# Weight-chunk buffers, matmul order in the feature-major block, the rsqrt refinement, and spacing of interleaved tasks

A Trainium2 kernel in Tile, reviewed for correctness before it was run.

## The reference

~~~python
import jax, jax.numpy as jnp
from jax import lax
import numpy as np
D_MODEL = 2048
BATCH = 1
SEQ = 256
DEPTH = 1
CHUNK = 64
Q_BLOCK = 128
EPS = 1e-6
MIX_WIDTH = D_MODEL
N_GROUPS = 4
GROUP_WIDTH = MIX_WIDTH // N_GROUPS
CONV_WIDTH = 3
POOL_WINDOWS = (2, 4, 8, 16)
POOL_GROUP_DIM = GROUP_WIDTH // len(POOL_WINDOWS)
GLA_HEADS = 4
GLA_VALUE_DIM = GROUP_WIDTH // GLA_HEADS
GLA_KEY_DIM = GLA_VALUE_DIM // 2
GLA_RANK = 16
GLA_TAU = 16.0
FOX_HEADS = 4
FOX_HEAD_DIM = GROUP_WIDTH // FOX_HEADS
FOX_GATE_BIAS = 3.0
D_FF = -(-8 * D_MODEL // (3 * 256)) * 256
IN_SPLITS = (
    GROUP_WIDTH, GROUP_WIDTH, GROUP_WIDTH,
    GROUP_WIDTH,
    GLA_HEADS * GLA_KEY_DIM, GLA_HEADS * GLA_KEY_DIM, GROUP_WIDTH, GROUP_WIDTH, GLA_RANK,
    GROUP_WIDTH, GROUP_WIDTH, GROUP_WIDTH, FOX_HEADS,
)
IN_COLS = sum(IN_SPLITS)
kernel_name = 'hybrid_conv_pool_gla_fox_trunk'
def _split_points():
    pts, acc = [], 0
    for s in IN_SPLITS[:-1]:
        acc += s
        pts.append(acc)
    return pts
def rmsnorm(x, g):
    xf = x.astype(jnp.float32)
    y = xf * lax.rsqrt(jnp.mean(xf * xf, axis=-1, keepdims=True) + EPS)
    return (y * g.astype(jnp.float32)).astype(x.dtype)
def short_gated_conv(b_gate, c_gate, h, conv_w):
    u = c_gate * h
    y = lax.conv_general_dilated(u, conv_w.astype(u.dtype), window_strides=(1,),
                                 padding=[(CONV_WIDTH - 1, 0)],
                                 dimension_numbers=('NWC', 'WIO', 'NWC'),
                                 feature_group_count=u.shape[-1])
    return b_gate * y
def multiscale_pool(p, pool_w, pool_scale):
    Bn, S, G = p.shape
    P = POOL_WINDOWS[-1]
    pg = p.astype(jnp.float32).reshape(Bn, S, len(POOL_WINDOWS), POOL_GROUP_DIM)
    cs = jnp.cumsum(jnp.pad(pg, ((0, 0), (P + 1, 0), (0, 0), (0, 0))), axis=1)
    t = jnp.arange(S, dtype=jnp.float32)
    diffs = []
    for gi, w in enumerate(POOL_WINDOWS):
        wsum = cs[:, P + 1:P + 1 + S, gi] - cs[:, P + 1 - w:P + 1 - w + S, gi]
        count = jnp.minimum(t + 1.0, float(w))[:, None]
        diffs.append(wsum / count - pg[:, :, gi])
    d = jnp.stack(diffs, axis=2)
    y = jnp.einsum('bsgc,gcd->bsgd', d, pool_w.astype(jnp.float32))
    return (y.reshape(Bn, S, G) * pool_scale.astype(jnp.float32)).astype(p.dtype)
def gated_linear_attention(q, k, v, g, a_low, w_decay, b_decay, out_g):
    Bn, S, _ = q.shape
    H, K, V = GLA_HEADS, GLA_KEY_DIM, GLA_VALUE_DIM
    N = S // CHUNK
    f32 = jnp.float32
    def chunks(t, d):
        return t.astype(f32).reshape(Bn, N, CHUNK, H, d).transpose(1, 0, 2, 3, 4)
    log_a = jax.nn.log_sigmoid((a_low @ w_decay + b_decay).astype(f32)) / GLA_TAU
    cum = jnp.cumsum(chunks(log_a, K), axis=2)
    qs = chunks(q, K) * (K ** -0.5)
    ks = chunks(k, K)
    vs = chunks(v, V)
    def step(state, inp):
        qc, kc, vc, cc = inp
        decay = jnp.exp(-jnp.abs(cc[:, :, None] - cc[:, None, :]))
        scores = jnp.einsum('bthk,btshk,bshk->bhts', qc, decay, kc)
        o_intra = jnp.einsum('bhts,bshv->bthv', scores, vc)
        o_inter = jnp.einsum('bthk,bhkv->bthv', qc * jnp.exp(cc), state)
        last = cc[:, -1]
        k_dec = kc * jnp.exp(last[:, None] - cc)
        state = state * jnp.exp(last)[..., None] + jnp.einsum('bshk,bshv->bhkv', k_dec, vc)
        return state, o_intra + o_inter
    state0 = jnp.zeros((Bn, H, K, V), f32)
    _, o = lax.scan(step, state0, (qs, ks, vs, cum))
    o = o.transpose(1, 0, 2, 3, 4).reshape(Bn, S, H, V)
    o = rmsnorm(o, out_g) * jax.nn.silu(g.astype(f32)).reshape(Bn, S, H, V)
    return o.reshape(Bn, S, H * V).astype(q.dtype)
def forgetting_attention(q, k, v, f_logit, q_g, k_g, b_f):
    Bn, S, _ = q.shape
    H, Dh = FOX_HEADS, FOX_HEAD_DIM
    q = rmsnorm(q.reshape(Bn, S, H, Dh), q_g)
    k = rmsnorm(k.reshape(Bn, S, H, Dh), k_g)
    v = v.reshape(Bn, S, H, Dh)
    log_f = jax.nn.log_sigmoid((f_logit + b_f).astype(jnp.float32))
    F = jnp.cumsum(log_f, axis=1).transpose(0, 2, 1)
    n_blk = S // Q_BLOCK
    q_blocks = q.reshape(Bn, n_blk, Q_BLOCK, H, Dh).transpose(1, 0, 2, 3, 4)
    F_blocks = F.reshape(Bn, H, n_blk, Q_BLOCK).transpose(2, 0, 1, 3)
    key_pos = jnp.arange(S)
    scale = Dh ** -0.5
    def attend_block(args):
        q_blk, F_blk, blk = args
        logits = jnp.einsum('bqhd,bshd->bhqs', q_blk, k).astype(jnp.float32) * scale
        logits = logits + F_blk[..., :, None] - F[..., None, :]
        q_pos = blk * Q_BLOCK + jnp.arange(Q_BLOCK)
        logits = jnp.where(key_pos[None, :] <= q_pos[:, None], logits, -jnp.inf)
        p = jax.nn.softmax(logits, axis=-1).astype(v.dtype)
        return jnp.einsum('bhqs,bshd->bqhd', p, v)
    out = lax.map(attend_block, (q_blocks, F_blocks, jnp.arange(n_blk)))
    return out.transpose(1, 0, 2, 3, 4).reshape(Bn, S, H * Dh)
def hybrid_mixer(u, w_in, conv_w, pool_w, pool_scale, gla_w_decay, gla_b_decay, gla_out_g,
                 fox_q_g, fox_k_g, fox_b_f, w_out):
    z = u @ w_in
    (cb, cc, ch, pu, gq, gk, gv, gg, ga, fq, fk, fv, ff) = jnp.split(z, _split_points(), axis=-1)
    y_a = short_gated_conv(cb, cc, ch, conv_w)
    y_b = multiscale_pool(pu, pool_w, pool_scale)
    y_c = gated_linear_attention(gq, gk, gv, gg, ga, gla_w_decay, gla_b_decay, gla_out_g)
    y_d = forgetting_attention(fq, fk, fv, ff, fox_q_g, fox_k_g, fox_b_f)
    y = jnp.concatenate([y_a.astype(u.dtype), y_b.astype(u.dtype),
                         y_c.astype(u.dtype), y_d.astype(u.dtype)], axis=-1)
    return y @ w_out
def swiglu_ffn(u, w_gate, w_up, w_down):
    return (jax.nn.silu(u @ w_gate) * (u @ w_up)) @ w_down
def setup_inputs(seed: int = 0) -> dict:
    key = jax.random.key(seed)
    ks = jax.random.split(key, 17)
    f32 = jnp.float32
    def nrm(k, shape, scale):
        return jax.random.normal(k, shape, f32) * scale
    G = GROUP_WIDTH
    return {
        'x': nrm(ks[0], (BATCH, SEQ, D_MODEL), 1.0),
        'norm_mix_g': 1.0 + nrm(ks[1], (DEPTH, D_MODEL), 0.02),
        'w_in': nrm(ks[2], (DEPTH, D_MODEL, IN_COLS), D_MODEL ** -0.5),
        'conv_w': nrm(ks[3], (DEPTH, CONV_WIDTH, 1, G), CONV_WIDTH ** -0.5),
        'pool_w': nrm(ks[4], (DEPTH, len(POOL_WINDOWS), POOL_GROUP_DIM, POOL_GROUP_DIM), POOL_GROUP_DIM ** -0.5),
        'pool_scale': 1.0 + nrm(ks[5], (DEPTH, G), 0.02),
        'gla_w_decay': nrm(ks[6], (DEPTH, GLA_RANK, GLA_HEADS * GLA_KEY_DIM), GLA_RANK ** -0.5),
        'gla_b_decay': nrm(ks[7], (DEPTH, GLA_HEADS * GLA_KEY_DIM), 0.1),
        'gla_out_g': 1.0 + nrm(ks[8], (DEPTH, GLA_VALUE_DIM), 0.02),
        'fox_q_g': 1.0 + nrm(ks[9], (DEPTH, FOX_HEAD_DIM), 0.02),
        'fox_k_g': 1.0 + nrm(ks[10], (DEPTH, FOX_HEAD_DIM), 0.02),
        'fox_b_f': FOX_GATE_BIAS + nrm(ks[11], (DEPTH, FOX_HEADS), 0.1),
        'w_out': nrm(ks[12], (DEPTH, MIX_WIDTH, D_MODEL), MIX_WIDTH ** -0.5),
        'norm_ffn_g': 1.0 + nrm(ks[13], (DEPTH, D_MODEL), 0.02),
        'w_gate': nrm(ks[14], (DEPTH, D_MODEL, D_FF), D_MODEL ** -0.5),
        'w_up': nrm(ks[15], (DEPTH, D_MODEL, D_FF), D_MODEL ** -0.5),
        'w_down': nrm(ks[16], (DEPTH, D_FF, D_MODEL), D_FF ** -0.5),
    }
def reference(x, norm_mix_g, w_in, conv_w, pool_w, pool_scale, gla_w_decay, gla_b_decay, gla_out_g,
              fox_q_g, fox_k_g, fox_b_f, w_out, norm_ffn_g, w_gate, w_up, w_down):
    h = x
    for l in range(DEPTH):
        u = rmsnorm(h, norm_mix_g[l])
        h = h + hybrid_mixer(u, w_in[l], conv_w[l], pool_w[l], pool_scale[l], gla_w_decay[l],
                             gla_b_decay[l], gla_out_g[l], fox_q_g[l], fox_k_g[l], fox_b_f[l], w_out[l])
        u = rmsnorm(h, norm_ffn_g[l])
        h = h + swiglu_ffn(u, w_gate[l], w_up[l], w_down[l])
    return h
_first_inputs = setup_inputs
def setup_inputs(seed=0):
    import zlib
    import numpy as np
    out = dict(_first_inputs(seed))
    spreads = {}
    factors = {'norm_mix_g': 2.677,
     'pool_scale': 28.028,
     'gla_b_decay': 5.38,
     'gla_out_g': 35.257,
     'fox_q_g': 30.065,
     'fox_k_g': 29.697,
     'fox_b_f': 64.0,
     'norm_ffn_g': 12.544}
    for name, (base, spread) in spreads.items():
        noise = np.random.default_rng([zlib.crc32(name.encode()), seed]).standard_normal(out[name].shape)
        drawn = base * np.exp(spread * noise) if base else spread * noise
        out[name] = __import__('jax').numpy.asarray(drawn.astype(out[name].dtype))
    for name, factor in factors.items():
        out[name] = (out[name] * factor).astype(out[name].dtype)
    return out
_narrow_inputs = setup_inputs
def setup_inputs(seed=0):
    out = dict(_narrow_inputs(seed))
    wider = {'pool_scale': 3.25, 'gla_out_g': 3.27, 'fox_q_g': 8.54, 'fox_k_g': 8.66}
    for name, times in wider.items():
        mean = out[name].mean()
        out[name] = (mean + times * (out[name] - mean)).astype(out[name].dtype)
    return out
_drawn_inputs = setup_inputs
def setup_inputs(seed=0):
    import zlib
    import numpy as np
    out = dict(_drawn_inputs(seed))
    spreads = {}
    factors = {}
    for name, (base, spread) in spreads.items():
        noise = np.random.default_rng([zlib.crc32(name.encode()), seed]).standard_normal(out[name].shape)
        drawn = base * np.exp(spread * noise) if base else spread * noise
        out[name] = __import__('jax').numpy.asarray(drawn.astype(out[name].dtype))
    for name, factor in factors.items():
        out[name] = (out[name] * factor).astype(out[name].dtype)
    return out
~~~

## The kernel before

This version passed the check below.

~~~python
from contextlib import ExitStack
import numpy as np
import concourse.bass as bass
import concourse.tile as tile
from concourse import mybir
from concourse._compat import with_exitstack
F32 = mybir.dt.float32
BF16 = mybir.dt.bfloat16
F32R = mybir.dt.float32r
U8 = mybir.dt.uint8
AF = mybir.ActivationFunctionType
ALU = mybir.AluOpType
AX = mybir.AxisListType
P = 128
T = 256
D = 2048
KT = D // P
FF = 5632
FT = FF // P
EPS = 1e-6
LOOK = 3
AHEAD = 200
WARM = 10
LEVELS = (32, 16, 8, 4, 2, 1)
CB, CC, CH, PU = 0, 512, 1024, 1536
GQ, GK, GV, GG, GA = 2048, 2304, 2560, 3072, 3584
FQ, FK, FV, FGATE = 3600, 4112, 4624, 5136
P_G1, P_G2, P_CONV, P_PSC, P_BDEC, P_OUTG, P_FQG, P_FKG, P_BF = 0, 16, 32, 44, 48, 50, 51, 52, 53
NPAR = 54
C_ID, C_ONE, C_CAUS, C_RST, C_CNT, NCON = 0, 128, 384, 640, 896, 960
def shape_constants():
    c = np.zeros((P, NCON), np.float32)
    i = np.arange(P)
    s, t = i[:, None], i[None, :]
    c[:, C_ID:C_ID + P] = s == t
    c[:, C_ONE:C_ONE + T] = 1.0
    c[:, C_CAUS + P:C_CAUS + T] = np.where(t <= s, 0.0, -1e30)
    c[:, C_RST:C_RST + T] = (np.arange(T) % 64) != 0
    for g in range(4):
        n = 2 << g
        c[:, C_CNT + 16 * g:C_CNT + 16 * (g + 1)] = np.float32(1.0) / np.minimum(np.arange(16) + 1, n).astype(np.float32)
    m = [(s // (2 * h) == t // (2 * h)) & (s // h != t // h) for h in LEVELS]
    m.append((s < 64) & (t >= 64))
    return c, np.stack(m, axis=1).astype(np.float32)
@with_exitstack
def trunk_kernel(ctx: ExitStack, tc: tile.TileContext, a, out):
    nc = tc.nc
    V, S, PE = nc.vector, nc.scalar, nc.tensor
    keep = ctx.enter_context(tc.tile_pool(name="keep", bufs=1))
    wpool = ctx.enter_context(tc.tile_pool(name="wpool", bufs=4))
    ev = ctx.enter_context(tc.tile_pool(name="ev", bufs=2))
    psA = ctx.enter_context(tc.tile_pool(name="psA", bufs=6, space=bass.MemoryType.PSUM))
    psM = ctx.enter_context(tc.tile_pool(name="psM", bufs=2, space=bass.MemoryType.PSUM))
    def acc():
        return psA.tile([P, 512], F32, name="acc")
    def misc():
        return psM.tile([P, 512], F32, name="misc")
    xT = keep.tile([P, KT, T], F32, name="xT")
    u = keep.tile([P, KT, 2, T], F32R, name="u")
    rb = keep.tile([P, T], F32, name="rb")
    con = keep.tile([P, NCON], F32, name="con")
    par = keep.tile([P, NPAR], F32, name="par")
    rcol = keep.tile([P, 2], F32, name="rcol")
    mixer = ExitStack()
    mx = mixer.enter_context(tc.tile_pool(name="mx", bufs=1))
    k4 = mixer.enter_context(tc.tile_pool(name="k4", bufs=7))
    k2 = mixer.enter_context(tc.tile_pool(name="k2", bufs=2))
    y = mx.tile([P, KT, 2, T], F32R, name="y")
    msk = mx.tile([P, 7, P], U8, name="msk")
    wdec = mx.tile([16, T], F32, name="wdec")
    poolw = mx.tile([P, 4, P], F32, name="poolw")
    wsm = y[:, 0:4].rearrange("p a b t -> p (a b t)").rearrange("p (k c) -> p k c", k=KT)
    wsm_raw = k2.tile([P, KT, 20], F32, name="wsm_raw", tag="ar", bufs=2)
    ident = con[:, C_ID:C_ID + P]
    ones = con[:, C_ONE:C_ONE + P]
    staged = {}
    issued = [0]
    total = a["wall"].shape[0]
    def stage_through(n, ahead=AHEAD, parts=1):
        while issued[0] <= min(n, total - 1):
            i = issued[0]
            raw = wpool.tile([P, 1024], F32, name="raw", bufs=4)
            hi = wpool.tile([P, 1024], F32R, name="hi")
            lo = wpool.tile([P, 1024], F32R, name="lo")
            with tc.high_priority(offset=ahead):
                for q in range(parts):
                    c = slice(q * 1024 // parts, (q + 1) * 1024 // parts)
                    nc.sync.dma_start(out=raw[:, c], in_=a["wall"][i][:, c])
                    S.copy(out=hi[:, c], in_=raw[:, c])
                    V.tensor_tensor(out=lo[:, c], in0=raw[:, c], in1=hi[:, c].bitcast(F32), op=ALU.subtract)
            staged[i] = (hi, lo)
            issued[0] += 1
    tasks, others = [], []
    used = [0]
    def side(n, queue=tasks):
        while n > 0 and queue:
            try:
                next(queue[0])
                n -= 1
            except StopIteration:
                queue.pop(0)
    def next_chunk():
        i = used[0]
        used[0] += 1
        stage_through(i + LOOK)
        return staged.pop(i)
    def block_fm(rhs, order, steps=0, tail=False):
        b = [acc(), acc()]
        n = len(order)
        for c0 in range(0, n, 4):
            hi, lo = next_chunk()
            hi = hi.rearrange("p (k c) -> p k c", k=4)
            lo = lo.rearrange("p (k c) -> p k c", k=4)
            for kk in range(4):
                k = order[c0 + kk]
                first, last = c0 + kk == 0, c0 + kk == n - 1
                if tail:
                    continue
                for m in range(2):
                    cs = slice(m * P, (m + 1) * P)
                    def whole():
                        PE.matmul(b[m], lhsT=hi[:, kk, cs], rhs=rhs[:, k], start=first, stop=last)
                    def rest():
                        PE.matmul(b[m][:, T:], lhsT=lo[:, kk, cs], rhs=rhs[:, k, 0], start=False, stop=False,
                                  skip_group_check=True)
                    for f in (whole, rest) if first else (rest, whole):
                        f()
            if tail:
                turns = [(kk, m) for kk in range(4) for m in range(2)]
                if c0 + 4 == n:
                    turns = [(kk, m) for m in range(2) for kk in range(4)]
                for kk, m in turns:
                    k = order[c0 + kk]
                    cs = slice(m * P, (m + 1) * P)
                    o = b[m][:, :T]
                    PE.matmul(o, lhsT=hi[:, kk, cs], rhs=rhs[:, k, 0], start=c0 + kk == 0, stop=False)
                    PE.matmul(o, lhsT=hi[:, kk, cs], rhs=rhs[:, k, 1], start=False, stop=False)
                    PE.matmul(o, lhsT=lo[:, kk, cs], rhs=rhs[:, k, 0], start=False, stop=c0 + kk == n - 1)
            side(steps)
            side(1, others)
        return b
    def block_lead():
        banks = [acc(), acc()]
        for c in range(KT // 2):
            hi, lo = [v.rearrange("p (k c) -> p k c", k=2) for v in next_chunk()]
            for kk in range(2):
                k = 2 * c + kk
                for part, h in ((hi, 0), (hi, 1), (lo, 0)):
                    for m in range(4):
                        PE.matmul(banks[m // 2][:, (m % 2) * T:(m % 2 + 1) * T], lhsT=part[:, kk, m * P:(m + 1) * P],
                                  rhs=u[:, k, h], start=k == 0 and m % 2 == 0 and part is hi and h == 0,
                                  stop=k == KT - 1 and part is lo, skip_group_check=True)
            if c > 2:
                side(1)
        return [b.rearrange("p (m t) -> p m t", m=2) for b in banks]
    def block_tm(steps=0):
        b = [acc(), acc()]
        for c0 in range(0, KT, 2):
            hi, lo = next_chunk()
            hi = hi.rearrange("p (k c) -> p k c", k=2)
            lo = lo.rearrange("p (k c) -> p k c", k=2)
            for kk in range(2):
                k = c0 + kk
                for t in range(2):
                    ts = slice(t * P, (t + 1) * P)
                    PE.matmul(b[t], lhsT=u[:, k, 0, ts], rhs=hi[:, kk], start=k == 0, stop=False)
                    PE.matmul(b[t], lhsT=u[:, k, 1, ts], rhs=hi[:, kk], start=False, stop=False)
                    PE.matmul(b[t], lhsT=u[:, k, 0, ts], rhs=lo[:, kk], start=False, stop=k == KT - 1)
            side(steps)
            side(1, others)
        return b
    def halves(bank):
        t1 = ev.tile([P, T], F32, name="t1")
        S.copy(out=t1, in_=bank[:, T:])
        t2 = ev.tile([P, T], F32, name="t2")
        V.tensor_tensor(out=t2, in0=bank[:, :T], in1=t1, op=ALU.add)
        return t2
    def split_into(dst, src):
        S.copy(out=dst[:, 0], in_=src)
        V.tensor_tensor(out=dst[:, 1], in0=src, in1=dst[:, 0].bitcast(F32), op=ALU.subtract)
    def split_scaled(dst, src, scale):
        S.activation(out=dst[:, 0], in_=src, func=AF.Copy, scale=scale)
        V.scalar_tensor_tensor(out=dst[:, 1], in0=src, scalar=scale, in1=dst[:, 0].bitcast(F32),
                               op0=ALU.mult, op1=ALU.subtract)
    def rsqrt_of(dst, src, pool, mul, n):
        w = pool.tile([P, 64 if pool is ev else 3 * n], F32, name=f"rs{n}")
        v, r, q = [w[:, i * n:(i + 1) * n] for i in range(3)]
        V.tensor_scalar(out=v, in0=src, scalar1=mul, scalar2=EPS, op0=ALU.mult, op1=ALU.add)
        S.activation(out=r, in_=v, func=AF.Sqrt)
        V.reciprocal(out=r, in_=r)
        V.tensor_tensor(out=q, in0=r, in1=r, op=ALU.mult)
        V.tensor_tensor(out=q, in0=q, in1=v, op=ALU.mult)
        V.tensor_scalar(out=q, in0=q, scalar1=-0.5, scalar2=1.5, op0=ALU.mult, op1=ALU.add)
        V.tensor_tensor(out=dst, in0=r, in1=q, op=ALU.mult)
    def token_rstd(sq):
        ps = misc()
        for t in range(2):
            PE.matmul(ps[:, t:t + 1], lhsT=sq[:, t * P:(t + 1) * P], rhs=con[:, C_ONE:C_ONE + 1], start=True, stop=True)
        rsqrt_of(rcol, ps[:, 0:2], ev, 1.0 / D, 2)
        yield
        yield
        ps2 = misc()
        for t in range(2):
            dg = ev.tile([P, P], F32, name="dg")
            V.tensor_scalar(out=dg, in0=ident, scalar1=rcol[:, t:t + 1], scalar2=None, op0=ALU.mult)
            PE.matmul(ps2[:, t * P:(t + 1) * P], lhsT=ones, rhs=dg, start=True, stop=True)
        S.copy(out=rb, in_=ps2[:, :T])
        yield
    first = tc.high_priority(offset=1000)
    first.__enter__()
    idle = k2.tile([P, 512], BF16, name="idle", tag="ee", bufs=1)
    V.memset(idle, 0.0)
    S.copy(out=rcol, in_=idle[:, 0:2])
    warm = misc()
    for i in range(WARM):
        PE.matmul(warm, lhsT=idle[:, 0:P], rhs=idle, start=True, stop=True)
    def split_u(k):
        g = par[:, P_G1 + k:P_G1 + k + 1]
        S.activation(out=u[:, k, 0], in_=xT[:, k], func=AF.Copy, scale=g)
        V.scalar_tensor_tensor(out=u[:, k, 1], in0=xT[:, k], scalar=g, in1=u[:, k, 0].bitcast(F32),
                               op0=ALU.mult, op1=ALU.subtract)
    nc.scalar.dma_start(out=par, in_=a["par"])
    V.memset(wsm.bitcast(F32), 0.0)
    for j in range(KT // 2):
        for ks in (slice(0, 1), slice(1, 2)) if j == 0 else (slice(2 * j, 2 * j + 2),):
            nc.sync.dma_start(out=xT[:, ks], in_=a["xT"][:, ks])
            if ks.start == 0:
                stage_through(0, 0, 2)
            for k in range(ks.start, ks.stop):
                split_u(k)
        stage_through(j, 0, 2)
    nc.sync.dma_start(out=wsm_raw, in_=a["wsm"])
    stage_through(8, 0)
    nc.sync.dma_start(out=con, in_=a["con"])
    first.__exit__(None, None, None)
    nc.sync.dma_start(out=wdec, in_=a["wdec"])
    sq = mx.tile([P, T], F32, name="sq")
    bs = acc()
    def first_norm():
        for j in range(4):
            part = k4.tile([P, 4, T], F32, name="sqp", tag="k4")
            S.activation(out=part, in_=xT[:, 4 * j:4 * j + 4], func=AF.Square)
            if j == 0:
                total_sq = part
            else:
                V.tensor_tensor(out=total_sq, in0=total_sq, in1=part, op=ALU.add)
            yield
        half = total_sq[:, 0:2]
        V.tensor_tensor(out=half, in0=half, in1=total_sq[:, 2:4], op=ALU.add)
        V.tensor_tensor(out=sq, in0=half[:, 0], in1=half[:, 1], op=ALU.add)
    def split_small():
        for c, w, s0 in ((0, 16, 0), (32, 4, 16)):
            S.copy(out=wsm[:, :, c:c + w], in_=wsm_raw[:, :, s0:s0 + w])
            V.tensor_tensor(out=wsm[:, :, 64 + c:64 + c + w], in0=wsm_raw[:, :, s0:s0 + w],
                            in1=wsm[:, :, c:c + w].bitcast(F32), op=ALU.subtract)
    def log_sigmoid(m, e, part, shape):
        S.activation(out=e, in_=e, func=AF.Exp, scale=-1.0)
        yield
        z = k2.tile(shape, F32, name="lsz", tag="qe", bufs=2)[part]
        V.tensor_scalar(out=z, in0=e, scalar1=2.0, scalar2=None, op0=ALU.add)
        w = k2.tile(shape, F32, name="lsw", tag="ke", bufs=2)[part]
        V.reciprocal(out=w, in_=z)
        yield
        yield
        yield
        yield
        V.tensor_tensor(out=z, in0=e, in1=w, op=ALU.mult)
        V.tensor_tensor(out=w, in0=z, in1=z, op=ALU.mult)
        yield
        V.tensor_scalar(out=e, in0=w, scalar1=1.0 / 13, scalar2=None, op0=ALU.mult)
        for c in (11, 9, 7, 5, 3):
            V.scalar_tensor_tensor(out=e, in0=e, scalar=1.0 / c, in1=w, op0=ALU.add, op1=ALU.mult)
            yield
        V.scalar_tensor_tensor(out=e, in0=e, scalar=1.0, in1=z, op0=ALU.add, op1=ALU.mult)
        V.scalar_tensor_tensor(out=m, in0=e, scalar=-2.0, in1=m, op0=ALU.mult, op1=ALU.add)
        yield
    gqT = k2.tile([P, 2, T], F32, name="gqT", bufs=1)
    gkT = k2.tile([P, 2, T], F32, name="gkT", bufs=1)
    cum = k2.tile([P, 2, T], F32, name="cum", bufs=1)
    pt = [k2.tile([P, 4, P], F32, name=f"pt{i}", bufs=1) for i in range(3)]
    fmin = mx.tile([36, T], F32, name="fmin")
    fe = fcum = mx.tile([36, T], F32, name="fe")
    fhl = [mx.tile([36, T], F32R, name=f"fhl{i}") for i in range(2)]
    sel = mx.tile([36, 512], F32R, name="sel")
    fcol = mx.tile([P, 2, 4], F32, name="fcol")
    fsel = slice(32, 36)
    def gates():
        t1 = k2.tile([36, 512], F32, name="sm1", tag="qe", bufs=2)
        S.copy(out=t1, in_=bs[64:100])
        t2 = k2.tile([36, 512], F32, name="sm2", tag="ke", bufs=2)
        V.tensor_tensor(out=t2, in0=bs[0:36], in1=t1, op=ALU.add)
        z = k2.tile([36, T], F32, name="smz", tag="qe", bufs=2)
        V.tensor_tensor(out=z, in0=t2[:, :T], in1=t2[:, T:], op=ALU.add)
        V.tensor_tensor(out=z, in0=z, in1=rb[0:36], op=ALU.mult)
        yield
        fs = slice(32, 36)
        bf = par[fs, P_BF:P_BF + 1]
        V.tensor_scalar(out=fmin[fs], in0=z[fs], scalar1=bf, scalar2=0.0, op0=ALU.add, op1=ALU.min)
        S.activation(out=fe[fs], in_=z[fs], func=AF.Abs, bias=bf)
        ps = misc()
        for f in range(2):
            PE.matmul(ps[:, f * T:(f + 1) * T], lhsT=wdec[:, f * P:(f + 1) * P], rhs=z[0:16], start=True, stop=True)
        m = k2.tile([P, 2, T], F32, name="gm", tag="ar", bufs=2)
        e = k2.tile([P, 2, T], F32, name="ge", tag="ee", bufs=1)
        for f in range(2):
            bd = par[:, P_BDEC + f:P_BDEC + f + 1]
            pf = ps[:, f * T:(f + 1) * T]
            V.tensor_scalar(out=m[:, f], in0=pf, scalar1=bd, scalar2=0.0, op0=ALU.add, op1=ALU.min)
            S.activation(out=e[:, f], in_=pf, func=AF.Abs, bias=bd)
        yield
        yield from log_sigmoid(m, e, slice(0, P), [P, 2, T])
        for f in range(2):
            V.tensor_tensor_scan(out=cum[:, f], data0=con[:, C_RST:C_RST + T], data1=m[:, f], initial=0.0,
                                 op0=ALU.mult, op1=ALU.add)
        yield
    def forget():
        fs = slice(32, 36)
        yield from log_sigmoid(fmin[fs], fe[fs], fs, [36, T])
        V.tensor_tensor_scan(out=fcum[fs], data0=con[fs, C_ONE:C_ONE + T], data1=fmin[fs], initial=0.0,
                             op0=ALU.mult, op1=ALU.add)
        V.tensor_scalar(out=sel[fs].rearrange("p (h q) -> p h q", h=4),
                        in0=ident[fs, 32:36, None].broadcast_to([4, 4, P]), scalar1=-1.0, scalar2=None, op0=ALU.mult)
        V.tensor_copy(out=fhl[0][fs], in_=fcum[fs])
        V.tensor_tensor(out=fhl[1][fs], in0=fcum[fs], in1=fhl[0][fs].bitcast(F32), op=ALU.subtract)
        yield
        yield
        ps = misc()
        for t in range(2):
            PE.transpose(out=ps[:, t * 4:t * 4 + 4], in_=fcum[fs, t * P:(t + 1) * P], identity=ident[fs, 32:36])
        V.tensor_copy(out=fcol.rearrange("p t h -> p (t h)"), in_=ps[:, 0:8])
        yield
    def scores(qe, ke, pairs):
        banks = [misc(), misc()]
        for n, (st, tt) in enumerate(pairs):
            for h in range(4):
                b = slice(64 * (h % 2), 64 * (h % 2) + 64)
                c = 2 * n + h // 2
                PE.matmul(banks[h % 2][:, c * P:(c + 1) * P], lhsT=ke[b, h // 2, st * P:(st + 1) * P],
                          rhs=qe[b, h // 2, tt * P:(tt + 1) * P], start=True, stop=True)
        return [x[:, :2 * len(pairs) * P].rearrange("p (c t) -> p c t", t=P) for x in banks]
    def gla():
        V.tensor_copy(out=msk, in_=msk_raw)
        a64 = None
        args = [(gqT, gkT)]
        for li in range(9):
            if li < 8:
                ar = k2.tile([P, 2, T], F32, name="ar", bufs=2)
                if li < 6:
                    h = LEVELS[li]
                    cv = cum.rearrange("p f (n two h) -> p (f n) two h", two=2, h=h)
                    av = ar.rearrange("p f (n two h) -> p (f n) two h", two=2, h=h)
                    ref = cv[:, :, 0, h - 1:h].broadcast_to([P, T // h, h])
                    V.tensor_tensor(out=av[:, :, 0], in0=ref, in1=cv[:, :, 0], op=ALU.subtract)
                    V.tensor_tensor(out=av[:, :, 1], in0=cv[:, :, 1], in1=ref, op=ALU.subtract)
                else:
                    cv = cum.rearrange("p f (c t) -> p f c t", c=4)
                    av = ar.rearrange("p f (c t) -> p f c t", c=4)
                    def last(c):
                        return cv[:, :, c, 63:64].broadcast_to([P, 2, 64])
                    if li == 6:
                        for c in (0, 2):
                            V.tensor_tensor(out=av[:, :, c], in0=last(c), in1=cv[:, :, c], op=ALU.subtract)
                            V.tensor_copy(out=av[:, :, c + 1], in_=cv[:, :, c + 1])
                        a64 = av
                    else:
                        V.tensor_tensor(out=av[:, :, 0], in0=a64[:, :, 0], in1=last(1), op=ALU.add)
                        V.tensor_tensor(out=av[:, :, 1], in0=last(1), in1=cv[:, :, 1], op=ALU.subtract)
                        V.tensor_copy(out=av[:, :, 2], in_=cv[:, :, 2])
                        V.tensor_tensor(out=av[:, :, 3], in0=cv[:, :, 3], in1=last(2), op=ALU.add)
                yield
                ee = k2.tile([P, 2, T], F32, name="ee", bufs=1)
                S.activation(out=ee, in_=ar, func=AF.Exp, scale=1.0 / 16)
                qe = k2.tile([P, 2, T], F32, name="qe", bufs=2)
                V.tensor_tensor(out=qe, in0=gqT, in1=ee, op=ALU.mult)
                yield
                ke = k2.tile([P, 2, T], F32, name="ke", bufs=2)
                V.tensor_tensor(out=ke, in0=gkT, in1=ee, op=ALU.mult)
                args.append((qe, ke))
                yield
            if li == 1:
                yield
                yield
            qa, ka = args.pop(0)
            if li < 8:
                for ps, dst in zip(scores(qa, ka, ((0, 0), (1, 1))), pt):
                    if li == 0:
                        V.tensor_tensor(out=dst, in0=ps, in1=ident[:, None, :].broadcast_to([P, 4, P]), op=ALU.mult)
                    else:
                        V.copy_predicated(out=dst, mask=msk[:, li - 1][:, None, :].broadcast_to([P, 4, P]), data=ps)
                    yield
            else:
                for ps, e in zip(scores(qa, ka, ((0, 1),)), range(2)):
                    S.copy(out=pt[2][:, 2 * e:2 * e + 2], in_=ps)
                yield
    def head_rstd(dst, src, n):
        s2 = k2.tile([P, n, P], F32, name="hsq", tag="ar", bufs=2)
        S.activation(out=s2, in_=src, func=AF.Square)
        V.tensor_reduce(out=dst, in_=s2, axis=AX.X, op=ALU.add)
    def gla_out(gv, sgg):
        ob = k4.tile([P, 2, 4, P], F32, name="ob", tag="k4")
        ss = mx.tile([P, 8], F32, name="gss")
        for t in range(2):
            ps = misc()
            for h in range(4):
                o = ps[:, h * P:(h + 1) * P]
                vs = slice(h * P, (h + 1) * P)
                if t == 0:
                    PE.matmul(o, lhsT=pt[h % 2][:, h // 2], rhs=gv[:, 0, vs], start=True, stop=True)
                else:
                    PE.matmul(o, lhsT=pt[2][:, 2 * (h % 2) + h // 2], rhs=gv[:, 0, vs], start=True, stop=False)
                    PE.matmul(o, lhsT=pt[h % 2][:, 2 + h // 2], rhs=gv[:, 1, vs], start=False, stop=True)
            S.copy(out=ob[:, t], in_=ps.rearrange("p (h v) -> p h v", h=4))
            head_rstd(ss[:, 4 * t:4 * t + 4], ob[:, t], 4)
            yield
        rs = mx.tile([P, 8], F32, name="grs")
        rsqrt_of(rs, ss, mx, 1.0 / P, 8)
        for _ in range(4):
            yield
        obv = ob.rearrange("p t h v -> p (t h) v")
        V.tensor_tensor(out=sgg, in0=sgg, in1=obv, op=ALU.mult)
        yield
        V.tensor_tensor(out=obv, in0=sgg, in1=rs[:, :, None].broadcast_to([P, 8, P]), op=ALU.mult)
        yield
        yield
        yield
        yield
        yield
        og = par[:, P_OUTG:P_OUTG + 1]
        for h in range(4):
            ps = misc()
            for t in range(2):
                PE.transpose(out=ps[:, t * P:(t + 1) * P], in_=ob[:, t, h], identity=ident)
            split_scaled(y[:, 8 + h], ps[:, :T], og)
            yield
    def fox_qk(qk, qkT):
        ss = mx.tile([P, 16], F32, name="fss")
        for i in range(4):
            head_rstd(ss[:, 4 * i:4 * i + 4], qk[i // 2][:, i % 2].rearrange("p (h d) -> p h d", h=4), 4)
            yield
        rs = mx.tile([P, 16], F32, name="frs")
        rsqrt_of(rs, ss, mx, 1.0 / P, 16)
        for _ in range(3):
            yield
        for i in range(2):
            qn = k4.tile([P, 8, P], F32, name="qn", tag="k4")
            V.tensor_tensor(out=qn, in0=qk[i].rearrange("p t (h d) -> p (t h) d", h=4),
                            in1=rs[:, 8 * i:8 * i + 8, None].broadcast_to([P, 8, P]), op=ALU.mult)
            yield
            yield
            yield
            qT = k4.tile([P, 4, T], F32, name="qT", tag="k4")
            g = par[:, P_FQG + i:P_FQG + i + 1]
            for h in range(4):
                ps = misc()
                for t in range(2):
                    PE.transpose(out=ps[:, t * P:(t + 1) * P], in_=qn[:, t * 4 + h], identity=ident)
                if i == 0:
                    V.tensor_scalar(out=qT[:, h], in0=ps[:, :T], scalar1=g, scalar2=float(P) ** -0.5,
                                    op0=ALU.mult, op1=ALU.mult)
                else:
                    S.activation(out=qT[:, h], in_=ps[:, :T], func=AF.Copy, scale=g)
                yield
            qkT.append(qT)
    def fox(qkT, fv):
        qT, kT = qkT
        mxv = mx.tile([P, 2, 4], F32, name="mxv")
        sm = mx.tile([P, 2, 4], F32, name="sm")
        fs = slice(32, 36)
        fb = k4.tile([P, 4, T], F32, name="fb", tag="k4")
        for e in range(2):
            ps = misc()
            for h in (2 * e, 2 * e + 1):
                for i in range(2):
                    PE.matmul(ps[:, (h % 2) * T:(h % 2 + 1) * T], lhsT=sel[fs, h * P:(h + 1) * P], rhs=fhl[i][fs],
                              start=i == 0, stop=i == 1)
            S.copy(out=fb[:, 2 * e:2 * e + 2], in_=ps.rearrange("p (h s) -> p h s", h=2))
            yield
        pr = []
        caus = con[:, None, C_CAUS + P:C_CAUS + T].broadcast_to([P, 4, P])
        for t in range(2):
            n = (t + 1) * P
            if t:
                lg = k4.tile([P, 4, n], F32, name="lg1", tag="k4")
            else:
                lg = k2.tile([P, 4, n], F32, name="lg0", tag="ke", bufs=2)
            V.tensor_tensor(out=lg[:, :, t * P:], in0=fb[:, :, t * P:n], in1=caus, op=ALU.add)
            if t:
                V.tensor_copy(out=lg[:, :, :P], in_=fb[:, :, :P])
            yield
            for h in range(4):
                ps = misc()
                PE.matmul(ps[:, :n], lhsT=qT[:, h, t * P:(t + 1) * P], rhs=kT[:, h, :n], start=True, stop=True)
                V.scalar_tensor_tensor(out=lg[:, h], in0=ps[:, :n], scalar=fcol[:, t, h:h + 1], in1=lg[:, h],
                                       op0=ALU.add, op1=ALU.add)
                yield
            V.tensor_reduce(out=mxv[:, t], in_=lg, axis=AX.X, op=ALU.max)
            yield
            yield
            V.tensor_tensor(out=lg, in0=lg, in1=mxv[:, t, :, None].broadcast_to([P, 4, n]), op=ALU.subtract)
            S.activation(out=lg, in_=lg, func=AF.Exp)
            yield
            yield
            V.tensor_reduce(out=sm[:, t], in_=lg, axis=AX.X, op=ALU.add)
            V.reciprocal(out=sm[:, t], in_=sm[:, t])
            yield
            yield
            V.tensor_tensor(out=lg, in0=lg, in1=sm[:, t, :, None].broadcast_to([P, 4, n]), op=ALU.mult)
            pr.append(lg)
            yield
            yield
        yield
        pT0 = k4.tile([P, 4, T], F32, name="pT0", tag="k4")
        pT1 = k2.tile([P, 4, P], F32, name="pT1", tag="qe", bufs=2)
        for h in range(5):
            if h < 4:
                ps = misc()
                PE.transpose(out=ps[:, 0:P], in_=pr[0][:, h], identity=ident)
                PE.transpose(out=ps[:, P:2 * P], in_=pr[1][:, h, 0:P], identity=ident)
                PE.transpose(out=ps[:, 2 * P:3 * P], in_=pr[1][:, h, P:], identity=ident)
                S.copy(out=pT0[:, h], in_=ps[:, :T])
                S.copy(out=pT1[:, h], in_=ps[:, T:T + P])
                yield
            if h:
                ps = misc()
                hs = slice((h - 1) * P, h * P)
                PE.matmul(ps[:, 0:T], lhsT=fv[:, 0, hs], rhs=pT0[:, h - 1], start=True, stop=False)
                PE.matmul(ps[:, P:T], lhsT=fv[:, 1, hs], rhs=pT1[:, h - 1], start=False, stop=True)
                split_into(y[:, 11 + h], ps[:, :T])
                yield
    def pool(pp):
        ps2 = [mx.tile([P, 16 + T], F32, name=f"psum{e}") for e in range(2)]
        for e in range(2):
            V.memset(ps2[e][:, 0:16], 0.0)
        for i in range(4):
            src = pp[:, i]
            for e in range(i + 1):
                s = ps2[e % 2]
                d = 1 << e
                V.tensor_tensor(out=s[:, 16:], in0=src[:, 16:], in1=src[:, 16 - d:16 + T - d], op=ALU.add)
                src = s
                if e % 2:
                    yield
            df = k2.tile([P, T], F32, name="df", tag="ar", bufs=2)
            V.scalar_tensor_tensor(out=df[:, 16:], in0=s[:, 32:], scalar=1.0 / (2 * d), in1=pp[:, i, 32:],
                                   op0=ALU.mult, op1=ALU.subtract)
            V.tensor_tensor(out=df[:, :16], in0=s[:, 16:32], in1=con[:, C_CNT + 16 * i:C_CNT + 16 * i + 16],
                            op=ALU.mult)
            V.tensor_tensor(out=df[:, :16], in0=df[:, :16], in1=pp[:, i, 16:32], op=ALU.subtract)
            yield
            yield
            ps = misc()
            PE.matmul(ps[:, :T], lhsT=poolw[:, i], rhs=df, start=True, stop=True)
            split_scaled(y[:, 4 + i], ps[:, :T], par[:, P_PSC + i:P_PSC + i + 1])
            yield
    every = list(range(KT))
    def twice(row):
        return row[:, None, :].broadcast_to([P, 2, T])
    def fm(dst, steps):
        b = block_fm(u, every, steps)
        for m in range(2):
            V.tensor_tensor(out=dst[m], in0=halves(b[m]), in1=rb, op=ALU.mult)
    def tm(name, steps, func=AF.Copy):
        d = k4.tile([P, 2, 512], F32, name=name, tag="k4")
        b = block_tm(steps)
        for t in range(2):
            S.activation(out=d[:, t], in_=b[t], func=func, scale=rcol[:, t:t + 1])
        return d
    tasks.append(first_norm())
    lead = block_lead()
    def finish_gq():
        split_small()
        yield from token_rstd(sq)
        V.scalar_tensor_tensor(out=gqT, in0=lead[0], scalar=0.125, in1=twice(rb), op0=ALU.mult, op1=ALU.mult)
        V.tensor_tensor(out=gkT, in0=lead[1], in1=twice(rb), op=ALU.mult)
        yield
    def small():
        for k in range(KT):
            PE.matmul(bs, lhsT=wsm[:, k], rhs=u[:, k], start=k == 0, stop=k == KT - 1)
        yield
    tasks.append(finish_gq())
    tasks.append(small())
    tasks.append(gates())
    msk_raw = k4.tile([P, 7, P], F32, name="msk_raw", tag="k4")
    nc.sync.dma_start(out=msk_raw, in_=a["msk"])
    tasks.append(gla())
    gv = tm("gv", 2)
    sgg = tm("sgg", 2, AF.Silu)
    tasks.append(gla_out(gv, sgg.rearrange("p t (h v) -> p (t h) v", h=4)))
    tasks.append(forget())
    fq = tm("fq", 3)
    fk = tm("fk", 3)
    qkT = []
    tasks.append(fox_qk((fq, fk), qkT))
    fv = tm("fv", 3)
    nc.sync.dma_start(out=poolw, in_=a["poolw"])
    tasks.append(fox(qkT, fv))
    pp = k4.tile([P, 4, 16 + T], F32, name="pp", tag="k4")
    V.memset(pp[:, :, 0:16], 0.0)
    for j in range(2):
        fm([pp[:, 2 * j + m, 16:] for m in range(2)], 2)
    others.append(pool(pp))
    cu = k4.tile([P, 4, 2 + T], F32, name="cu", tag="k4")
    V.memset(cu[:, :, 0:2], 0.0)
    for j in range(2):
        fm([cu[:, 2 * j + m, 2:] for m in range(2)], 2)
    for j in range(2):
        hb = k2.tile([P, 2, T], F32, name="hb", tag="ar", bufs=2)
        hb = [hb[:, m] for m in range(2)]
        fm(hb, 2)
        for m in range(2):
            V.tensor_tensor(out=cu[:, 2 * j + m, 2:], in0=cu[:, 2 * j + m, 2:], in1=hb[m], op=ALU.mult)
    cy = k4.tile([P, 4, T], F32, name="cy", tag="k4")
    def conv():
        for i in range(4):
            def wj(j):
                return par[:, P_CONV + 4 * j + i:P_CONV + 4 * j + i + 1]
            V.tensor_scalar(out=cy[:, i], in0=cu[:, i, 2:], scalar1=wj(2), scalar2=None, op0=ALU.mult)
            for j in range(2):
                V.scalar_tensor_tensor(out=cy[:, i], in0=cu[:, i, j:j + T], scalar=wj(j), in1=cy[:, i],
                                       op0=ALU.mult, op1=ALU.add)
                yield
    others.append(conv())
    for j in range(2):
        hb = k2.tile([P, 2, T], F32, name="hb", tag="ar", bufs=2)
        hb = [hb[:, m] for m in range(2)]
        fm(hb, 4)
        for m in range(2):
            i = 2 * j + m
            V.tensor_tensor(out=cy[:, i], in0=cy[:, i], in1=hb[m], op=ALU.mult)
            split_into(y[:, i], cy[:, i])
    side(10 ** 6)
    side(10 ** 6, others)
    order = list(range(8, 16)) + list(range(4, 8)) + list(range(4))
    for j in range(KT // 2):
        b = block_fm(y, order)
        for m in range(2):
            i = 2 * j + m
            t2 = halves(b[m])
            V.tensor_tensor(out=xT[:, i], in0=t2, in1=xT[:, i], op=ALU.add)
            split_scaled(u[:, i], xT[:, i], par[:, P_G2 + i:P_G2 + i + 1])
            s1 = k2.tile([P, T], F32, name="s1", tag="ar", bufs=2) if i else sq
            nc.gpsimd.tensor_tensor(out=s1, in0=xT[:, i], in1=xT[:, i], op=ALU.mult)
            if i:
                nc.gpsimd.tensor_tensor(out=sq, in0=sq, in1=s1, op=ALU.add)
    mixer.close()
    ffn = ctx.enter_context(tc.tile_pool(name="ffn", bufs=1))
    hT = ffn.tile([P, FT, 2, T], F32R, name="hT")
    def finish_h(j, b):
        gt = halves(b[0])
        V.tensor_tensor(out=gt, in0=gt, in1=rb, op=ALU.mult)
        S.activation(out=gt, in_=gt, func=AF.Silu)
        up = halves(b[1])
        V.tensor_tensor(out=up, in0=up, in1=rb, op=ALU.mult)
        V.tensor_tensor(out=up, in0=up, in1=gt, op=ALU.mult)
        split_into(hT[:, j], up)
        yield
    for j in range(FT):
        if j == 0:
            early = block_fm(u, every)
            tasks += [token_rstd(sq), finish_h(0, early)]
        else:
            tasks.append(finish_h(j, block_fm(u, every, 2)))
            if j > 1:
                side(10)
    side(10)
    for j in range(KT // 2):
        tail = j == KT // 2 - 1
        b = block_fm(hT, list(range(FT)), tail=tail)
        for m in range(2):
            i = 2 * j + m
            t2 = ev.tile([P, T], F32, name="t2") if tail else halves(b[m])
            V.tensor_tensor(out=t2, in0=b[m][:, :T] if tail else t2, in1=xT[:, i], op=ALU.add)
            nc.sync.dma_start(out=out[i * P:(i + 1) * P], in_=t2)
def pack_columns(w, groups, per):
    rows = w.shape[0]
    parts = []
    for cols in groups:
        v = np.concatenate([w[:, lo:hi] for lo, hi in cols], axis=1)
        v = v.reshape(rows // (per * P), per, P, v.shape[1]).transpose(0, 2, 1, 3)
        parts.append(v.reshape(v.shape[0], P, -1))
    return parts
def lay_out(inputs):
    f = {k: np.asarray(v) for k, v in inputs.items()}
    w_in, w_out, w_down = f["w_in"][0], f["w_out"][0], f["w_down"][0]
    w_gu = np.concatenate([f["w_gate"][0], f["w_up"][0]], axis=1)
    a = {}
    a["xT"] = f["x"][0].T.reshape(KT, P, T).transpose(1, 0, 2)
    par = np.zeros((P, NPAR), np.float32)
    par[:, P_G1:P_G1 + KT] = f["norm_mix_g"][0].reshape(KT, P).T
    par[:, P_G2:P_G2 + KT] = f["norm_ffn_g"][0].reshape(KT, P).T
    par[:, P_CONV:P_CONV + 12] = f["conv_w"][0].reshape(12, P).T
    par[:, P_PSC:P_PSC + 4] = f["pool_scale"][0].reshape(4, P).T
    par[:, P_BDEC:P_BDEC + 2] = f["gla_b_decay"][0].reshape(2, P).T
    par[:, P_OUTG] = f["gla_out_g"][0]
    par[:, P_FQG] = f["fox_q_g"][0]
    par[:, P_FKG] = f["fox_k_g"][0]
    par[32:36, P_BF] = f["fox_b_f"][0]
    a["par"] = par
    a["con"], a["msk"] = shape_constants()
    a["wdec"] = f["gla_w_decay"][0]
    a["poolw"] = f["pool_w"][0].transpose(1, 0, 2)
    small = np.concatenate([w_in[:, GA:GA + 16], w_in[:, FGATE:FGATE + 4]], axis=1)
    a["wsm"] = small.reshape(KT, P, 20).transpose(1, 0, 2)
    def wide(c0, n=1):
        return [[(c0 + 256 * i, c0 + 256 * (i + 1))] for i in range(n)]
    parts = pack_columns(w_in, [[(c, c + 512)] for c in (GQ, GV, GG, FQ, FK, FV)], 2)
    parts += pack_columns(w_in, wide(PU, 2) + wide(CC, 2) + wide(CH, 2) + wide(CB, 2), 4)
    rows = np.concatenate([w_out[1024:], w_out[512:1024], w_out[:512]], axis=0)
    parts += pack_columns(rows, wide(0, 8), 4)
    parts += pack_columns(w_gu, [[(j * P, (j + 1) * P), (FF + j * P, FF + (j + 1) * P)] for j in range(FT)], 4)
    parts += pack_columns(w_down, wide(0, 8), 4)
    a["wall"] = np.concatenate(parts, axis=0)
    return {k: np.ascontiguousarray(v) for k, v in a.items()}
def kernel(**inputs):
    import concourse.bacc as bacc
    from concourse.bass_utils import run_bass_kernel_spmd
    arrays = lay_out(inputs)
    nc = bacc.Bacc("TRN2", target_bir_lowering=False, num_devices=1)
    a = {k: nc.dram_tensor("in_" + k, v.shape, mybir.dt.from_np(v.dtype), kind="ExternalInput").ap()
         for k, v in arrays.items()}
    out = nc.dram_tensor("out_T", (D, T), F32, kind="ExternalOutput").ap()
    with tile.TileContext(nc) as tc:
        trunk_kernel(tc, a, out)
    r = run_bass_kernel_spmd(nc, [{"in_" + k: v for k, v in arrays.items()}], core_ids=[0])
    return np.ascontiguousarray(r.results[0]["out_T"].T)[None]
~~~

## The change

The split weight halves move from two rotating four-slot tags to eight single-slot tags with a slightly wider row, so that chunk `i` always lands in buffer `i % 4`. The feature-major block then runs each chunk's full-width `hi` matmuls as one run and its `lo` correction matmuls as another, the last chunk ending on the full-width run that closes the group. The Newton step of `rsqrt_of` shrinks by one Vector instruction. `dg` drops to one buffer to pay for the wider rows, and `gla_out` waits longer after its rsqrt.

~~~diff
--- before.py
+++ after.py
@@ -79,10 +79,9 @@
     def stage_through(n, ahead=AHEAD, parts=1):
         while issued[0] <= min(n, total - 1):
             i = issued[0]
             raw = wpool.tile([P, 1024], F32, name="raw", bufs=4)
-            hi = wpool.tile([P, 1024], F32R, name="hi")
-            lo = wpool.tile([P, 1024], F32R, name="lo")
+            hi, lo = [wpool.tile([P, 1040], F32R, name=f"{v}{i % 4}", bufs=1)[:, :1024] for v in ("hi", "lo")]
             with tc.high_priority(offset=ahead):
                 for q in range(parts):
                     c = slice(q * 1024 // parts, (q + 1) * 1024 // parts)
                     nc.sync.dma_start(out=raw[:, c], in_=a["wall"][i][:, c])
@@ -110,22 +109,20 @@
         for c0 in range(0, n, 4):
             hi, lo = next_chunk()
             hi = hi.rearrange("p (k c) -> p k c", k=4)
             lo = lo.rearrange("p (k c) -> p k c", k=4)
-            for kk in range(4):
-                k = order[c0 + kk]
-                first, last = c0 + kk == 0, c0 + kk == n - 1
-                if tail:
-                    continue
-                for m in range(2):
-                    cs = slice(m * P, (m + 1) * P)
-                    def whole():
-                        PE.matmul(b[m], lhsT=hi[:, kk, cs], rhs=rhs[:, k], start=first, stop=last)
-                    def rest():
-                        PE.matmul(b[m][:, T:], lhsT=lo[:, kk, cs], rhs=rhs[:, k, 0], start=False, stop=False,
-                                  skip_group_check=True)
-                    for f in (whole, rest) if first else (rest, whole):
-                        f()
+            if not tail:
+                turns = [(kk, m) for kk in range(4) for m in range(2)]
+                def whole():
+                    for kk, m in turns:
+                        PE.matmul(b[m], lhsT=hi[:, kk, m * P:(m + 1) * P], rhs=rhs[:, order[c0 + kk]],
+                                  start=c0 + kk == 0, stop=c0 + kk == n - 1)
+                def rest():
+                    for kk, m in turns:
+                        PE.matmul(b[m][:, T:], lhsT=lo[:, kk, m * P:(m + 1) * P], rhs=rhs[:, order[c0 + kk], 0],
+                                  start=False, stop=False, skip_group_check=True)
+                for f in (rest, whole) if c0 + 4 == n else (whole, rest):
+                    f()
             if tail:
                 turns = [(kk, m) for kk in range(4) for m in range(2)]
                 if c0 + 4 == n:
                     turns = [(kk, m) for m in range(2) for kk in range(4)]
@@ -188,11 +185,10 @@
         V.tensor_scalar(out=v, in0=src, scalar1=mul, scalar2=EPS, op0=ALU.mult, op1=ALU.add)
         S.activation(out=r, in_=v, func=AF.Sqrt)
         V.reciprocal(out=r, in_=r)
         V.tensor_tensor(out=q, in0=r, in1=r, op=ALU.mult)
-        V.tensor_tensor(out=q, in0=q, in1=v, op=ALU.mult)
-        V.tensor_scalar(out=q, in0=q, scalar1=-0.5, scalar2=1.5, op0=ALU.mult, op1=ALU.add)
-        V.tensor_tensor(out=dst, in0=r, in1=q, op=ALU.mult)
+        V.scalar_tensor_tensor(out=q, in0=q, scalar=-0.5, in1=v, op0=ALU.mult, op1=ALU.mult)
+        V.scalar_tensor_tensor(out=dst, in0=q, scalar=1.5, in1=r, op0=ALU.add, op1=ALU.mult)
     def token_rstd(sq):
         ps = misc()
         for t in range(2):
             PE.matmul(ps[:, t:t + 1], lhsT=sq[:, t * P:(t + 1) * P], rhs=con[:, C_ONE:C_ONE + 1], start=True, stop=True)
@@ -200,9 +196,9 @@
         yield
         yield
         ps2 = misc()
         for t in range(2):
-            dg = ev.tile([P, P], F32, name="dg")
+            dg = ev.tile([P, P], F32, name="dg", bufs=1)
             V.tensor_scalar(out=dg, in0=ident, scalar1=rcol[:, t:t + 1], scalar2=None, op0=ALU.mult)
             PE.matmul(ps2[:, t * P:(t + 1) * P], lhsT=ones, rhs=dg, start=True, stop=True)
         S.copy(out=rb, in_=ps2[:, :T])
         yield
@@ -413,9 +409,9 @@
             head_rstd(ss[:, 4 * t:4 * t + 4], ob[:, t], 4)
             yield
         rs = mx.tile([P, 8], F32, name="grs")
         rsqrt_of(rs, ss, mx, 1.0 / P, 8)
-        for _ in range(4):
+        for _ in range(8):
             yield
         obv = ob.rearrange("p t h v -> p (t h) v")
         V.tensor_tensor(out=sgg, in0=sgg, in1=obv, op=ALU.mult)
         yield
~~~

## The check

The check is the build for the chip, then a run in the instruction-level simulator with its race detector on. The run must end, and the outputs must be finite and agree with the reference within bounds. The ways it can end:

A. it passes
B. a data race: two accesses to the same memory (SBUF, PSUM or DRAM) that nothing orders, a PSUM bank conflict among them
C. a semaphore race: a wait that different increments can meet, or an increment or clear that is not ordered with a wait and can change what the wait sees
D. deadlock or hang: instructions wait on each other for ever, whether the build finds the cycle, the simulator stops, or the run times out
E. NaN or inf turns up in an output or on the way
F. wrong values: finite, but they differ from the reference by more than the check allows
G. a read of memory that was never written or still holds another tile's data, or an access out of bounds
H. the build refuses the kernel: no space, an operand or instruction that the hardware rules do not allow, or a check of the builder such as low-precision accumulation
I. the chip stops the program with an error

## The review, before the run

**Weight buffers (hang, stale data).** `stage_through` now uses `name=f"{v}{i % 4}", bufs=1`, so chunks 0, 4 and 8 share `hi0`. Nine chunks are staged before `block_lead` reads the first. That was already true with four slots, where chunk 4 had to wait for an earlier release. Now chunk i+4 waits for exactly chunk i. Accumulation orders chunks, so releases come in the same sequence.

In steady state `next_chunk` stages up to `i + LOOK`, so chunks i to i+3 are live, one per tag. Chunk i+4 is traced only after every matmul of chunk i. Every wait points to a lower chunk number, and `raw` still rotates over four slots, so no cycle forms.

The closures `whole` and `rest` are called at once, so late binding of `c0`, `hi` and `lo` is harmless. The slice `[:, :1024]` is an ordinary view, as with `k2.tile(...)[part]`. The last 16 columns are neither written nor read.

**Space.** Eight tiles grow from 4096 to 4160 bytes, which adds 512. `dg` gives back one 512-byte buffer. With 32-byte padding the mixer phase comes to about 212,800 bytes per partition before and after, against 212,992 (the Trainium skill, "SBUF — State Buffer", about 208 KiB usable). The margin is small but unchanged. The FFN phase is smaller: `hT` is 90,112 bytes against about 103,700 for the mixer pools.

**PSUM accumulation.** The first `whole` per bank has `start=True` over all 512 columns, so it clears the bank and sets every column. All later `whole` and `rest` matmuls add. By the Trainium skill, "PSUM — Partial Sum Buffer", a matmul without the first flag adds where the bit is set, so `rest` into `b[m][:, T:]` is correct in chunk 0.

The last chunk runs `rest` first, then `whole` with `stop` at `n - 1`, so nothing follows the close. Each bank receives the same products: `hi*u_hi` on the left, `hi*u_lo + lo*u_hi` on the right. Overlapping writes on one engine keep their order. The `tail` path is unchanged.

**Rsqrt.** The result is `((r*r*-0.5)*v + 1.5)*r`, the same Newton step. All operands are fp32 and start at partition 0.

**`dg` with one buffer.** The second diagonal waits for the first matmul, which needs only the first diagonal and `ps2`. There is no cycle.

**Extra yields in `gla_out` (least trusted place).** Yields through `gla` total 64. `gla_out` now takes steps 65–84 instead of 65–80, `forget` 85–99, `fox_qk` 100–120 and `fox` 121–157. The main stream offers 184 steps, and `side(10 ** 6)` drains the rest before `y` is used.

The shift changes the first-write order in tag `k4`, which has seven slots. It was fk, qn0, fv, pp, qT0, qn1, qT1, fb, cu. It becomes fk, fv, pp, qn0 (step 107), qT0 (110), qn1 (114), qT1 (117), cu, fb (121), lg1 (136), pT0 (150), cy.

- At qn0: fq, fk, fv, pp, qn0, five slots.
- At qT1: fv, pp, qT0, qn1, qT1, five slots.
- At fb: fv, pp, qT0, qT1, cu, fb, six slots.
- At lg1: seven slots, even with pp unreleased.
- At pT0: fb is free once lg1 has been filled, and the qT tiles after the logits.
- At cy: the qT tiles are already free, and `pool` can release pp without waiting for it.

No tile waits on a later tile of its tag.

In tag `ar` the fox `hsq` tiles fall at steps 100–103, still before `pool` and `hb`, so that order is unchanged. Tags `qe` and `ke` are used by the FIFO task queue alone from here on. `misc` tiles of `pool` and `fox` interleave differently, but each is filled and drained without needing a later one. `conv` still yields twice per `i`, so `cy[:, 0:2]` is complete after the four chunks of the first CB block.

**Races and uninitialised reads.** No manual semaphores are present. All dependencies go through tiles, and every read region is written earlier in the trace.

Chances: A 91%, B 1%, C 0.5%, D 3%, E 0.5%, F 1%, G 1%, H 2%, I 0%.

Forecast: A.

## The result

The version passed the check. It also gave the right result on a Trainium2 chip.

## Which parts matter

Each of these was run through the same check:

- the change without its part at lines 83 to 84 (from `hi = wpool.tile([P, 1024], F32R, name="hi")`) of the kernel before: passed the check
- the change without its part at lines 114 to 127 (from `for kk in range(4):`) of the kernel before: passed the check
- the change without its part at lines 204 to 204 (from `dg = ev.tile([P, P], F32, name="dg")`) of the kernel before: was refused by the build ("ValueError: Not enough space for pool "k2" with 26 kb per partition, max_allocated=0 in MemoryType.SB. There was 25.53125 kb per partition left /   Pool allocated at kernel.py:67 /   line 719, in kernel: trunk_kernel(tc, a, out)")

## Why

**Space is the tightest place, and a run decides it.** With `dg` left at two buffers, the build refused `k2`: it needs 26 kb per partition and 25.53125 kb were left. That is 26,624 against 26,144 bytes, short by 480.

The line `dg = ev.tile([P, P], F32, name="dg", bufs=1)` returns one 512-byte buffer, so 32 bytes stay free. The wider rows cost 8 × 64 = 512 bytes, which `dg` pays back exactly.

Omitting `bufs=1` on the new weight tags would give each the pool's four slots. That is 32 tiles of 4160 bytes, or 99,840 bytes more, so it cannot fit (not run).

**Weight buffers.** Chunk `i` lands in the single slot of `hi{i % 4}` and of `lo{i % 4}`. In code order chunk `i` is staged first and chunk `i + 4` later, so the later one waits for the matmuls of the earlier one.

At the start, nine chunks are staged before `block_lead` is traced. The matmuls of chunk `c` there need `u[:, 2c]` and `u[:, 2c + 1]`. These are split in trip `j = c` of the load loop, before chunk `c + 4` is staged, so no wait turns back on itself. The version with the old four-slot tags also passed, so the new tags are not needed for correctness.

**Order inside `block_fm`.** `for f in (rest, whole) if c0 + 4 == n else (whole, rest):` runs `whole` first in chunk 0. The `start` matmul of each bank covers all 512 columns, so every later `rest` finds its columns begun and adds to them. In the last chunk `rest` precedes `whole`, so the matmul with `stop` is the last one into each bank.

The old code asked for the first step; the new code asks only for the last chunk. The new order still puts the `start` matmul first because `n` is 16 or 44 at every call, so chunk 0 is never the last. With `n` equal to 4, `rest` would run first, and the `start` matmul would then overwrite its four `lo` products in each bank (not run). The version with the old order passed as well.

**The rsqrt step.** The old form is `r * (r*r*v*(-0.5) + 1.5)`. The new one computes `(r*r*-0.5)*v`, then `(q + 1.5)*r`, which is the same formula. Multiplying by -0.5 is exact away from underflow, so moving it costs no accuracy. With `op0` and `op1` exchanged in the last instruction it would be `q*1.5 + r`, a wrong value (not run).

**One `dg` buffer.** The second diagonal is written after the first matmul has read the first. That matmul needs only `ones`, the first diagonal and `ps2`, so it does not wait on the second.

**Four more yields in `gla_out`.** A yield orders no access; it moves where the later tasks are traced. The risk is the order of first writes in tag `k4`, which has seven slots. The review counts at most seven live tiles, at `lg1`, with none waiting on a later one. The pass shows that no deadlock arose there; it does not check the count itself.

`side(10 ** 6)` on both queues still finishes every task before `block_fm(y, order)` is traced.

**Not settled.** The rsqrt change and the yields were not left out separately, so they rest on the pass of the whole and on reading. No run shown tells why the rows are 1040 wide, and none gives timings.

## On a chip

A simulator pass leaves open what the chip's PSUM written-bits hold when the kernel starts, since they persist from earlier kernels (the Trainium skill, "PSUM — Partial Sum Buffer"). The code closes this in `block_fm` by a `start` matmul first in each bank, over all 512 columns, or over the 256 columns used in the `tail` call. The chip result was right as well, though only one chip result is reported.

## The review in hindsight

The forecast was right. The accumulation paragraph decided the numerics: "The first `whole` per bank has `start=True` over all 512 columns", followed by the check that each bank receives the same products. The slot count in `k4` did the same for the deadlock risk from the added yields, and the space paragraph saw that `dg` pays for the wider rows.

Three small flaws remain. The yields through `gla` total 63 (4 + 1 + 15 + 43, since the `else` branch of `gla` yields once), not 64, so the later step numbers are one too high. `fb` is therefore first written in step 120, before `cu`, with five tiles live at `fb` and six at `cu`; the count of seven at `lg1` and the conclusion stand. The space margin was taken from a ceiling of 212,992 bytes, which leaves about 192 bytes. The build's message, with 512 bytes returned by `dg`, puts the margin at 32. "Small but unchanged" still holds, but the ceiling was a rounded figure.

The accumulation paragraph also took for granted that chunk 0 is never the last chunk. The calls to `block_fm` show it: lists of 16 or 44 entries, four per chunk.

## What to carry to other kernels

When a buffer grows, find the buffer that pays for it and count to the byte: here the build refused the change without the 512 bytes from `dg`, and only 32 bytes remain with them. When matmuls of one PSUM group are reordered, check for every loop length that the `start` matmul still comes first in its bank, because a later `start` clears the written-bits and the earlier sums are overwritten. When only the spacing of interleaved tasks changes, count live tiles again for each shared tag.
